# A change to a kernel

A Trainium2 kernel in Tile for eight cores. Each change is traced through the code before it is run; then its result is given, and at the end why.

## The inputs

From the reference program:

~~~python
D_MODEL = 1024
BATCH = 1
SEQ = 256
DEPTH = 4
N_MIXERS = 3
SB_HEADS = 16
SB_HEAD_DIM = D_MODEL // SB_HEADS
SB_BLOCK = 128
SSD_EXPAND = 2
SSD_D_INNER = SSD_EXPAND * D_MODEL
SSD_HEAD_DIM = 64
SSD_HEADS = SSD_D_INNER // SSD_HEAD_DIM
SSD_GROUPS = 8
SSD_HPG = SSD_HEADS // SSD_GROUPS
SSD_STATE = 128
SSD_CONV = 4
SSD_CHUNK = 128
SSD_CONV_DIM = SSD_D_INNER + 2 * SSD_GROUPS * SSD_STATE
SSD_IN_DIM = SSD_D_INNER + SSD_CONV_DIM + SSD_HEADS
SSD_NORM_GROUP = SSD_D_INNER // SSD_GROUPS
SC_WIDTH = 3
D_FF = 2816
RMS_EPS = 1e-6
N_SB_LAYERS = (DEPTH + 2) // 3
N_SSD_LAYERS = (DEPTH + 1) // 3
N_SC_LAYERS = DEPTH // 3
kernel_name = "hybrid_sb_ssd_shortconv_macaron"
_drawn_inputs = setup_float32
def setup_float32(seed: int = 0) -> dict:
    key = jax.random.key(0)
    ks = jax.random.split(key, 24)
    f32 = jnp.float32
    def wn(k, shape, fan_in):
        return jax.random.normal(k, shape, f32) * (fan_in ** -0.5)
    def gain(k, shape):
        return 1.0 + 0.01 * jax.random.normal(k, shape, f32)
    dt0 = jnp.exp(jax.random.uniform(ks[14], (N_SSD_LAYERS, SSD_HEADS), f32)
                  * (np.log(0.1) - np.log(0.001)) + np.log(0.001))
    dt_bias = dt0 + jnp.log(-jnp.expm1(-dt0))
    return {
        "x": jax.random.normal(ks[0], (BATCH, SEQ, D_MODEL), f32),
        "ffn1_norm": gain(ks[1], (DEPTH, D_MODEL)),
        "ffn1_w_gu": wn(ks[2], (DEPTH, D_MODEL, 2 * D_FF), D_MODEL),
        "ffn1_w_down": wn(ks[3], (DEPTH, D_FF, D_MODEL), D_FF),
        "mix_norm": gain(ks[4], (DEPTH, D_MODEL)),
        "ffn2_norm": gain(ks[5], (DEPTH, D_MODEL)),
        "ffn2_w_gu": wn(ks[6], (DEPTH, D_MODEL, 2 * D_FF), D_MODEL),
        "ffn2_w_down": wn(ks[7], (DEPTH, D_FF, D_MODEL), D_FF),
        "sb_w_qkv": wn(ks[8], (N_SB_LAYERS, D_MODEL, 3 * D_MODEL), D_MODEL),
        "sb_w_o": wn(ks[9], (N_SB_LAYERS, D_MODEL, D_MODEL), D_MODEL),
        "ssd_w_in": wn(ks[10], (N_SSD_LAYERS, D_MODEL, SSD_IN_DIM), D_MODEL),
        "ssd_conv_w": wn(ks[11], (N_SSD_LAYERS, SSD_CONV, SSD_CONV_DIM), SSD_CONV),
        "ssd_conv_b": 0.01 * jax.random.normal(ks[12], (N_SSD_LAYERS, SSD_CONV_DIM), f32),
        "ssd_dt_bias": dt_bias,
        "ssd_a_log": jnp.log(jax.random.uniform(ks[15], (N_SSD_LAYERS, SSD_HEADS), f32, 1.0, 16.0)),
        "ssd_d": gain(ks[16], (N_SSD_LAYERS, SSD_HEADS)),
        "ssd_norm": gain(ks[17], (N_SSD_LAYERS, SSD_D_INNER)),
        "ssd_w_out": wn(ks[18], (N_SSD_LAYERS, SSD_D_INNER, D_MODEL), SSD_D_INNER),
        "sc_w_in": wn(ks[19], (N_SC_LAYERS, D_MODEL, 3 * D_MODEL), D_MODEL),
        "sc_conv_w": wn(ks[20], (N_SC_LAYERS, SC_WIDTH, D_MODEL), SC_WIDTH),
        "sc_w_out": wn(ks[21], (N_SC_LAYERS, D_MODEL, D_MODEL), D_MODEL),
        "final_norm": gain(ks[22], (D_MODEL,)),
    }
def setup_float32(seed=0):
    import zlib
    import numpy as np
    out = dict(_drawn_inputs(seed))
    spreads = {}
    factors = {'ffn1_norm': 5.483,
     'mix_norm': 2.973,
     'ffn2_norm': 7.427,
     'ssd_conv_b': 26.811,
     'ssd_d': 64.0,
     'ssd_norm': 56.256,
     'final_norm': 31.819}
    for name, (base, spread) in spreads.items():
        noise = np.random.default_rng([zlib.crc32(name.encode()), seed]).standard_normal(out[name].shape)
        drawn = base * np.exp(spread * noise) if base else spread * noise
        out[name] = __import__('jax').numpy.asarray(drawn.astype(out[name].dtype))
    for name, factor in factors.items():
        out[name] = (out[name] * factor).astype(out[name].dtype)
    return out
def setup_inputs():
    return {k: jnp.asarray(v).astype(jnp.bfloat16) for k, v in setup_float32(0).items()}
~~~

## The kernel

This version passes the check below.

~~~python
import numpy as np
import ml_dtypes
import concourse.bass as bass
from concourse import mybir
ACT = mybir.ActivationFunctionType
OP = mybir.AluOpType
BF = mybir.dt.bfloat16
F32 = mybir.dt.float32
SH8 = ("core_a", "core_b", "hbm")
GROUPS = [list(range(8))]
EPS = 1e-6
NEG = -1.0e30
NSUB = 12
SILU, LNEXP = "silu_and_others", "natural_log_exp_and_others"
DEPTH = 4
def input_shard_spec():
    return {
        "ffn1_w_down": (None, SH8, None),
        "ffn2_w_down": (None, SH8, None),
        "sb_w_o": (None, SH8, None),
        "ssd_w_out": (None, SH8, None),
        "sc_w_out": (None, SH8, None),
    }
class Kern:
    def __init__(self, tc, ins, outs, stack):
        self.tc, self.nc, self.ins, self.out = tc, tc.nc, ins, outs[0]
        ent = stack.enter_context
        self.cst = ent(tc.tile_pool(name="cst", bufs=1))
        self.wp = ent(tc.tile_pool(name="wts", bufs=4))
        self.w1 = ent(tc.tile_pool(name="wts1", bufs=1))
        self.act = ent(tc.tile_pool(name="act", bufs=2))
        self.ps = ent(tc.tile_pool(name="psg", bufs=4, space=bass.MemoryType.PSUM))
        self.psd = ent(tc.tile_pool(name="psd", bufs=2, space=bass.MemoryType.PSUM))
        self.pss = ent(tc.tile_pool(name="pss", bufs=2, space=bass.MemoryType.PSUM))
        self.pid = self.nc.sync.partition_id()
        self.bulk = []
        self.hooks = {}
        self.idle = []
    def defer(self, name, fn):
        self.hooks.setdefault(name, []).append(fn)
    def hook(self, name):
        for fn in self.hooks.pop(name, []):
            fn()
    def load(self, out, in_):
        d = self.nc.sync.dma_start(out, in_)
        if len(self.bulk) >= DEPTH + 6:
            self.tc.add_manual_dep(
                d.ins,
                self.bulk[-DEPTH].ins.name,
                mybir.DependencyInfo(mybir.DependencyClass.Sync, mybir.DependencyReason.DATA),
                reason="few loads ahead of an exchange",
            )
        self.bulk.append(d)
    def const(self, name, arr, dt, eng=None):
        np_dt = ml_dtypes.bfloat16 if dt == BF else np.float32
        table = self.nc.inline_tensor(np.ascontiguousarray(arr.astype(np_dt)), name=name + "_tab")
        t = self.cst.tile(list(arr.shape), dt, name=name)
        (eng or self.nc.sync).dma_start(t[:], table[:])
        return t
    def bank(self, name):
        return self.ps.tile([128, 512], F32, name=name, tag="gu")
    def small(self, name):
        return self.pss.tile([128, 512], F32, name=name, tag="ss")
    def setup(self):
        nc, cst, ins, pid = self.nc, self.cst, self.ins, self.pid
        self.table(SILU)
        x = ins["x"]
        self.xtm = cst.tile([128, 2, 1024], BF, name="xtm")
        xown = cst.tile([128, 2, 128], BF, name="xown")
        grow = cst.tile([13, 128], BF, name="grow")
        grow0 = cst.tile([8, 128], BF, name="grow0")
        nc.scalar.dma_start(self.xtm[:, 0, :], x[0, 0:128, :])
        self.ident = self.const("ident", np.eye(128), BF, nc.scalar)
        self.identf = cst.tile([128, 128], F32, name="identf")
        nc.gpsimd.tensor_copy(self.identf[:], self.ident[:])
        nc.scalar.dma_start(grow0[:], ins["ffn1_norm"][0].rearrange("(k p) -> k p", p=128))
        w0 = self.load_ffn(1, 0)
        nc.scalar.dma_start(self.xtm[:, 1, :], x[0, 128:256, :])
        for n, key in enumerate(("ffn1_norm", "mix_norm", "ffn2_norm")):
            nc.sync.dma_start(grow[n * 4 : n * 4 + 4, :], ins[key][:, bass.ds(pid * 128, 128)])
        nc.sync.dma_start(grow[12:13, :], ins["final_norm"][bass.ds(pid * 128, 128)].unsqueeze(0))
        nc.sync.dma_start(
            xown[:], x[0].rearrange("(h t) f -> t h f", h=2)[:, :, bass.ds(pid * 128, 128)]
        )
        self.mhalf = cst.tile([128, 1], F32, name="mhalf")
        nc.vector.memset(self.mhalf[:], -0.5)
        self.ones_c = cst.tile([128, 1], BF, name="ones_c")
        nc.vector.memset(self.ones_c[:], 1.0 / 1024.0)
        self.ones_8 = cst.tile([8, 1], F32, name="ones_8")
        nc.vector.memset(self.ones_8[:], 1.0)
        self.ones_f = cst.tile([128, 128], F32, name="ones_f")
        nc.gpsimd.memset(self.ones_f[:], 1.0)
        self.ones_n = cst.tile([128, 128], BF, name="ones_n")
        nc.gpsimd.memset(self.ones_n[:], 1.0 / 256.0)
        self.ones_r = cst.tile([1, 128], BF, name="ones_r")
        nc.gpsimd.memset(self.ones_r[:], 1.0)
        self.eps = cst.tile([128, 1], F32, name="eps")
        nc.vector.memset(self.eps[:], EPS)
        self.ones_8f = cst.tile([8, 128], F32, name="ones_8f")
        nc.vector.memset(self.ones_8f[:], 1.0)
        self.q2 = [cst.tile([128, 2, 128], BF, name=f"q2_{h}") for h in range(2)]
        for h in range(2):
            nc.gpsimd.memset(self.q2[h][:], 0.0)
        self.raw = cst.tile([128, 4, 259], BF, name="raw")
        nc.gpsimd.memset(self.raw[:, :, 0:3], 0.0)
        self.chb = cst.tile([128, 258], F32, name="chb")
        nc.gpsimd.memset(self.chb[:, 0:2], 0.0)
        self.xg, self.recv, self.ssall = self.shared
        self.msg = [cst.tile([128, 8, 128], BF, name=f"msg{h}") for h in range(2)]
        self.xag = [cst.tile([128, 128], BF, name=f"xag{h}") for h in range(2)]
        self.ssrow = [cst.tile([1, 128], F32, name=f"ssrow{h}") for h in range(2)]
        self.xres = [cst.tile([128, 128], F32, name=f"xres{h}") for h in range(2)]
        self.xresg = [cst.tile([128, 128], F32, name=f"xresg{h}") for h in range(2)]
        self.ms0 = [None, None]
        p = self.pss.tile([128, 8], BF, name="pt_g0", tag="ss")
        nc.tensor.transpose(p[:], grow0[:], self.ident[0:8, 0:8])
        self.gain0 = cst.tile([128, 8], F32, name="gain0")
        nc.vector.tensor_copy(self.gain0[:], p[:])
        self.first_x(0)
        def own():
            p = self.pss.tile([128, 13], BF, name="pt_g", tag="ss")
            nc.tensor.transpose(p[:], grow[:], self.ident[0:13, 0:13])
            self.gown = cst.tile([128, 13], F32, name="gown")
            nc.vector.tensor_copy(self.gown[:], p[:])
            p = self.pss.tile([128, 2, 128], BF, name="pt_o", tag="ss")
            for h in range(2):
                nc.tensor.transpose(p[:, h, :], xown[:, h, :], self.ident[:])
            for h in range(2):
                nc.scalar.copy(self.xres[h][:], p[:, h, :])
                nc.vector.tensor_scalar(self.xresg[h][:], p[:, h, :], self.gcol(1), None, OP.mult)
        self.defer("G", lambda: (self.first_x(1), self.defer("G", own)))
        return w0
    def first_x(self, h):
        nc = self.nc
        p = self.ps.tile([128, 8, 128], BF, name="pt_x", tag="gu")
        for k in range(8):
            nc.tensor.transpose(p[:, k, :], self.xtm[:, h, k * 128 : (k + 1) * 128], self.ident[:])
        nc.vector.tensor_tensor(
            self.xg[h][:, 0:4, :], p[:, 0:4, :], self.gain0[:, 0:4].unsqueeze(2).to_broadcast([128, 4, 128]), OP.mult
        )
        nc.vector.tensor_tensor(
            self.xg[h][:, 4:8, :], p[:, 4:8, :], self.gain0[:, 4:8].unsqueeze(2).to_broadcast([128, 4, 128]), OP.mult
        )
        junk = self.act.tile([128, 1024], BF, name="junk", tag="junk", bufs=1)
        ms = self.act.tile([128, 1], F32, name="ms0", tag="ms0")
        nc.scalar.activation(junk[:], self.xtm[:, h, :], ACT.Square, accum_out=ms[:])
        self.ms0[h] = ms
    def gcol(self, s):
        col = 12 if s == NSUB else (s % 3) * 4 + s // 3
        return self.gown[:, col : col + 1]
    def load_late(self):
        nc, cst, ins, pid = self.nc, self.cst, self.ins, self.pid
        i = np.arange(128)
        self.ntri = self.const("ntri", -(i[:, None] > i[None, :]).astype(np.float32), BF)
        self.nones = self.const("nones", -np.ones((128, 128)), BF)
        neg = np.where(i[:, None] < i[None, :], 0.0, NEG)
        self.aneg = self.const("aneg", np.stack([neg] * 2, 1), BF)
    def load_ssd_params(self):
        nc, cst, ins, pid = self.nc, self.cst, self.ins, self.pid
        i = np.arange(128)
        self.triu = self.const("triu", (i[:, None] <= i[None, :]).astype(np.float32), F32)
        neg = np.where(i[:, None] <= i[None, :], 0.0, NEG)
        self.sneg = self.const("sneg", np.stack([neg] * 4, 1), BF)
        self.brow = cst.tile([1, 4, 128], BF, name="brow")
        r = self.srows = cst.tile([25, 128], BF, name="srows")
        cw = ins["ssd_conv_w"][0]
        cb = ins["ssd_conv_b"]
        nc.sync.dma_start(r[0:8, :], cw[:, bass.ds(pid * 256, 256)].rearrange("k (c p) -> k c p", c=2))
        nc.sync.dma_start(r[8:12, :], cw[:, bass.ds(2048 + pid * 128, 128)])
        nc.sync.dma_start(r[12:16, :], cw[:, bass.ds(3072 + pid * 128, 128)])
        nc.sync.dma_start(r[16:18, :], cb[0, bass.ds(pid * 256, 256)].rearrange("(c p) -> c p", c=2))
        nc.sync.dma_start(self.brow[:, 0:2, :], cb[:, bass.ds(pid * 256, 256)].rearrange("o (c p) -> o c p", c=2))
        nc.sync.dma_start(self.brow[:, 2, :], cb[:, bass.ds(2048 + pid * 128, 128)])
        nc.sync.dma_start(self.brow[:, 3, :], cb[:, bass.ds(3072 + pid * 128, 128)])
        nc.sync.dma_start(r[18:19, :], cb[:, bass.ds(2048 + pid * 128, 128)])
        nc.sync.dma_start(r[19:20, :], cb[:, bass.ds(3072 + pid * 128, 128)])
        nc.sync.dma_start(r[20:22, :], ins["ssd_norm"][0, bass.ds(pid * 256, 256)].rearrange("(c p) -> c p", c=2))
        nc.sync.dma_start(r[22:25, :], ins["sc_conv_w"][0, :, bass.ds(pid * 128, 128)])
        hr = self.hrow = cst.tile([1, 12], BF, name="hrow")
        for n, key in enumerate(("ssd_dt_bias", "ssd_a_log", "ssd_d")):
            nc.sync.dma_start(hr[:, n * 4 : n * 4 + 4], ins[key][:, bass.ds(pid * 4, 4)])
    def prep_ssd(self):
        nc, cst = self.nc, self.cst
        p = self.pss.tile([128, 25], BF, name="pt_s", tag="ss")
        nc.tensor.transpose(p[:], self.srows[:], self.ident[0:25, 0:25])
        self.sp = cst.tile([128, 25], F32, name="sparam")
        nc.vector.tensor_copy(self.sp[:], p[:])
        p = self.small("pt_h")
        nc.tensor.matmul(p[:, 0:12], self.ones_r[:], self.hrow[:], start=True, stop=True)
        self.hp = cst.tile([128, 12], F32, name="hparam")
        nc.vector.tensor_copy(self.hp[:], p[:, 0:12])
        self.nega = cst.tile([128, 4], F32, name="nega")
        nc.scalar.activation(self.nega[:], self.hp[:, 4:8], ACT.Exp)
        nc.vector.tensor_scalar(self.nega[:], self.nega[:], -1.0, None, OP.mult)
        self.dch = cst.tile([128, 2], F32, name="dch")
        for c in range(2):
            for e in range(2):
                nc.vector.tensor_copy(
                    self.dch[e * 64 : e * 64 + 64, c : c + 1],
                    self.hp[e * 64 : e * 64 + 64, 8 + 2 * c + e : 9 + 2 * c + e],
                )
        self.diag = cst.tile([128, 4, 4, 128], BF, name="diag")
        def one(c, k):
            col = (k * 2 + c) if c < 2 else (8 + (c - 2) * 4 + k)
            nc.gpsimd.tensor_scalar(
                self.diag[:, c, k, :], self.ident[:], self.sp[:, col : col + 1], None, OP.mult
            )
        self.dskip = cst.tile([128, 2, 128], BF, name="dskip")
        for c in range(2):
            nc.vector.tensor_scalar(self.dskip[:, c, :], self.ident[:], self.dch[:, c : c + 1], None, OP.mult)
        self.idle += [lambda c=c, k=k: one(c, k) for c in range(4) for k in range(4)]
    def load_ffn(self, which, layer):
        pid = self.pid
        gu = self.wp.tile([128, 8, 704], BF, name="wgu", tag="wgu")
        wd = self.wp.tile([128, 3, 1024], BF, name="wd", tag="wd")
        src = self.ins[f"ffn{which}_w_gu"][layer].rearrange("(k p) f -> p k f", p=128)
        for a in range(2):
            for kk in range(4):
                ks = slice(kk * 2, kk * 2 + 2)
                self.load(gu[:, ks, a * 352 : a * 352 + 352], src[:, ks, bass.ds(a * 2816 + pid * 352, 352)])
        sd = self.ins[f"ffn{which}_w_down"][layer]
        for m, n in ((0, 128), (1, 128), (2, 96)):
            self.load(wd[0:n, m, :], sd[m * 128 : m * 128 + n, :])
        return gu, wd
    def load_3(self, key, j, out_key):
        pid = self.pid
        w = self.w1.tile([128, 8, 384], BF, name="w3", tag="w3")
        src = self.ins[key][j].rearrange("(k p) f -> p k f", p=128)
        for n in range(3):
            for kk in range(2):
                ks = slice(kk * 4, kk * 4 + 4)
                self.load(w[:, ks, n * 128 : n * 128 + 128], src[:, ks, bass.ds(n * 1024 + pid * 128, 128)])
        wo = self.w1.tile([128, 1024], BF, name="wo", tag="wo")
        self.load(wo[:], self.ins[out_key][j])
        return w, wo
    def load_ssd(self):
        pid = self.pid
        w = self.w1.tile([128, 8, 772], BF, name="wssd")
        src = self.ins["ssd_w_in"][0].rearrange("(k p) f -> p k f", p=128)
        for dst, off, n in ((256, 2048, 256), (512, 4096, 128), (640, 5120, 128), (0, 0, 256)):
            for kk in range(2):
                ks = slice(kk * 4, kk * 4 + 4)
                self.load(w[:, ks, dst : dst + n], src[:, ks, bass.ds(off + pid * n, n)])
        self.load(w[:, :, 768:772], src[:, :, bass.ds(6144 + pid * 4, 4)])
        wo = self.w1.tile([128, 2, 1024], BF, name="wso")
        so = self.ins["ssd_w_out"][0].rearrange("(k p) f -> p k f", p=128)
        for k in range(2):
            self.load(wo[:, k, :], so[:, k, :])
        return w, wo
    def load_sub(self, s):
        layer, part = divmod(s, 3)
        if part != 1:
            return self.load_ffn(1 if part == 0 else 2, layer)
        if layer % 3 == 0:
            return self.load_3("sb_w_qkv", layer // 3, "sb_w_o")
        if layer % 3 == 1:
            return self.load_ssd()
        return self.load_3("sc_w_in", 0, "sc_w_out")
    def next_sem(self):
        s = self.cc.sems[self.sem_i]
        self.sem_i += 1
        return s
    def r_tok(self, h, p):
        nc = self.nc
        b = self.act.tile([128, 1], F32, name="rsq", tag="rsq")
        if self.ms0[h] is not None:
            nc.vector.tensor_scalar(b[:], self.ms0[h][:], 1.0 / 1024.0, EPS, OP.mult, OP.add)
            self.ms0[h] = None
        else:
            nc.tensor.matmul(p[:, 256:257], self.ssall[h][:], self.ones_8[:], start=True, stop=True)
            nc.vector.tensor_scalar(b[:], p[:, 256:257], EPS, None, OP.add)
        r = self.act.tile([128, 1], F32, name="rtok", tag="rtok", bufs=4)
        nc.gpsimd.tensor_tensor(r[:], b[:], self.mhalf[:], OP.pow)
        return r
    def r_both(self, h, p):
        nc = self.nc
        nc.tensor.matmul(p[:, 0:128], self.ones_8f[:], self.ssall[h][:], start=True, stop=True)
        nc.tensor.matmul(p[:, 128:129], self.ssall[h][:], self.ones_8[:], start=True, stop=True)
        return self.rsqrt(p[:, 0:129], 129, "rboth")
    def rsqrt(self, ms, n, tag):
        nc = self.nc
        r = self.act.tile([128, n], F32, name="rs", tag=tag)
        nc.scalar.activation(r[:], ms, ACT.Ln, bias=self.eps[:])
        nc.scalar.activation(r[:], r[:], ACT.Exp, scale=-0.5)
        return r
    def out_proj(self, h, s, parts, scale):
        nc = self.nc
        pd = [self.psd.tile([128, 4, 128], F32, name="pd", tag="pd") for _ in range(2)]
        n = len(parts)
        for i, (lhs, rhs, pre) in enumerate(parts):
            if pre is not None:
                pre()
            for f in range(8):
                nc.tensor.matmul(
                    pd[f // 4][:, f % 4, :],
                    lhs(f),
                    rhs,
                    start=i == 0 and f % 4 == 0,
                    stop=i == n - 1,
                    skip_group_check=True,
                )
        msg = self.msg[h]
        for b in range(2):
            nc.scalar.activation(msg[:, 4 * b : 4 * b + 2, :], pd[b][:, 0:2, :], ACT.Copy, scale=scale)
            nc.vector.tensor_scalar(msg[:, 4 * b + 2 : 4 * b + 4, :], pd[b][:, 2:4, :], scale, None, OP.mult)
        self.hook("S3")
        self.broadcast(self.recv[h], self.msg[h], rearrange="R p S f -> S p R f")
        keep = {}
        self.defer("S1", lambda: self.owner_sum(h, s, keep))
        self.defer("S2", lambda: self.owner_stats(h, s, keep))
    def broadcast(self, dst, src, **pattern):
        sem = self.next_sem()
        n = self.cc.remote_dma_broadcast_einops(dst[:], src[:], remote_sem=sem, **pattern)
        self.cc.wait_inc(sem, n, acquire=[dst[:]])
    def owner_sum(self, h, s, keep):
        nc = self.nc
        p = keep["p"] = self.small("psum")
        for k in range(8):
            nc.tensor.matmul(p[:, 0:128], self.ident[:], self.recv[h][:, k, :], start=k == 0, stop=k == 7)
        nc.vector.scalar_tensor_tensor(
            self.xag[h][:], p[:, 0:128], self.gcol(s + 1), self.xresg[h][:], OP.mult, OP.add
        )
        self.broadcast(self.xg[h], self.xag[h], repeat="R p f -> S p R f")
        def rest():
            nc.vector.tensor_tensor(self.xres[h][:], p[:, 0:128], self.xres[h][:], OP.add)
            sq = keep["sq"] = self.act.tile([128, 128], BF, name="sq", tag="sq")
            nc.scalar.activation(sq[:], self.xres[h][:], ACT.Square)
        self.defer("S1b", rest)
    def owner_stats(self, h, s, keep):
        self.hook("S1b")
        nc, p = self.nc, keep["p"]
        nc.tensor.matmul(p[0:1, 128:256], self.ones_c[:], keep["sq"][:], start=True, stop=True)
        nc.scalar.copy(self.ssrow[h][:], p[0:1, 128:256])
        self.broadcast(self.ssall[h], self.ssrow[h], repeat="R p f -> S (R p) f")
        if s + 2 <= NSUB:
            self.defer(
                "S3",
                lambda: nc.scalar.activation(self.xresg[h][:], self.xres[h][:], ACT.Copy, scale=self.gcol(s + 2)),
            )
    def proj(self, out, w, lo, n, h):
        for k in range(8):
            self.nc.tensor.matmul(out, w[:, k, lo : lo + n], self.xg[h][:, k, :], start=k == 0, stop=k == 7)
    def proj_tok(self, out, w, lo, n, h, mid=None):
        for k in range(8):
            if k == 4 and mid is not None:
                mid()
            self.nc.tensor.matmul(out, self.xg[h][:, k, :], w[:, k, lo : lo + n], start=k == 0, stop=k == 7)
    def rb(self, r, n):
        return r[:, 0:128].unsqueeze(1).to_broadcast([128, n, 128])
    def table(self, name):
        self.nc.scalar.preload_act_table_set(name)
    def ffn(self, h, s, w):
        nc = self.nc
        gu, wd = w
        sizes = (128, 128, 96)
        pg = self.bank("pgate")
        pr = self.small("pr")
        rs = []
        self.proj_tok(pg[:, 0:352], gu, 0, 352, h, lambda: rs.append(self.r_tok(h, pr)))
        r = rs[0]
        self.hook("G")
        pt = self.pss.tile([128, 3, 128], BF, name="pth", tag="ss")
        hs, ht, pu = [], [], []
        for m in range(3):
            hs.append(self.act.tile([128, 128], BF, name="hs", tag=f"hs{m}"))
            ht.append(self.act.tile([128, 128], BF, name="ht", tag=f"ht{m}"))
        def up(m):
            pu.append(self.bank("pup"))
            self.proj_tok(pu[m][:, 0 : sizes[m]], gu, 352 + m * 128, sizes[m], h)
        def mul(m):
            n = sizes[m]
            nc.vector.scalar_tensor_tensor(
                hs[m][:, 0:n], pu[m][:, 0:n], r[:], sg[:, m * 128 : m * 128 + n], OP.mult, OP.mult
            )
        def tr(m):
            n = sizes[m]
            nc.tensor.transpose(pt[0:n, m, :], hs[m][:, 0:n], self.ident[:])
            nc.scalar.copy(ht[m][0:n, :], pt[0:n, m, :])
        sg = self.act.tile([128, 352], F32, name="sg", tag="sg")
        nc.scalar.activation(sg[:], pg[:, 0:352], ACT.Silu, scale=r[:])
        up(0)
        mul(0)
        up(1)
        mul(1)
        self.hook("S1")
        tr(0)
        self.hook("S1b")
        up(2)
        mul(2)
        tr(1)
        pre = (None, lambda: (self.hook("S2"), tr(2)), None)
        parts = [
            (lambda f, m=m, n=n: wd[0:n, m, f * 128 : f * 128 + 128], ht[m][0:n, :], pre[m])
            for m, n in enumerate(sizes)
        ]
        self.out_proj(h, s, parts, 0.5)
        for fn in self.idle[:4]:
            fn()
        self.idle = self.idle[4:]
    def softplus(self, out, z, shape, tag):
        nc = self.nc
        a = self.act.tile(shape, F32, name="spa", tag=tag + "a")
        nc.scalar.activation(a[:], z, ACT.Abs)
        nc.scalar.activation(a[:], a[:], ACT.Exp, scale=-1.0)
        nc.scalar.activation(out, a[:], ACT.Ln, bias=1.0)
    def attention(self, h, s, w, st):
        nc = self.nc
        wqkv, wo = w
        if h == 0:
            self.table(LNEXP)
        p = self.bank("pqkv")
        pr = self.small("pr")
        rs = []
        def stats():
            nc.tensor.matmul(pr[:, 0:1], self.ssall[h][:], self.ones_8[:], start=True, stop=True)
            rs.append(self.rsqrt(pr[:, 0:1], 1, "ratt"))
        self.proj_tok(p[:, 0:384], wqkv, 0, 384, h, stats)
        r = rs[0]
        qk = self.act.tile([128, 256], BF, name="qk", tag="qk")
        v = self.act.tile([128, 128], BF, name="v", tag="v")
        nc.scalar.activation(qk[:], p[:, 0:256], ACT.Copy, scale=r[:])
        nc.vector.tensor_scalar(v[:], p[:, 256:384], r[:], None, OP.mult)
        yield
        if h == 0:
            self.hook("S1")
        pt = self.pss.tile([128, 2, 128], BF, name="ptq", tag="ss")
        for a in range(2):
            nc.tensor.transpose(pt[:, a, :], qk[:, a * 128 : a * 128 + 128], self.ident[:])
        q = self.q2[h]
        kt = self.act.tile([128, 128], BF, name="kt", tag="kt")
        for e in range(2):
            es = slice(e * 64, e * 64 + 64)
            nc.vector.tensor_scalar(q[es, e, :], pt[es, 0, :], 0.125, None, OP.mult)
        nc.scalar.copy(kt[:], pt[:, 1, :])
        st["k"].append(kt)
        st["v"].append(v)
        nb = h + 1
        n = 2 * nb
        pz = self.bank("pz").rearrange("p (b t) -> p b t", b=4)
        for kb in range(nb):
            o = pz[:, 2 * kb : 2 * kb + 2, :]
            nc.tensor.matmul(o, st["k"][kb][:], q[:], start=True, stop=kb < h)
            if kb == h:
                nc.tensor.matmul(o, self.ident[:], self.aneg[:], start=False, stop=True)
        if h == 0:
            self.hook("S2")
        l1 = self.act.tile([128, 4, 128], F32, name="l1", tag="l1")
        self.softplus(l1[:, 0:n, :], pz[:, 0:n, :], [128, n, 128], f"sp{n}")
        sp = self.act.tile([128, 4, 128], BF, name="spl", tag="spl")
        nc.vector.scalar_tensor_tensor(sp[:, 0:n, :], pz[:, 0:n, :], 0.0, l1[:, 0:n, :], OP.max, OP.add)
        lb = self.act.tile([128, 4, 128], F32, name="lb", tag="lb")
        nc.vector.scalar_tensor_tensor(lb[:, 0:n, :], pz[:, 0:n, :], 0.0, l1[:, 0:n, :], OP.min, OP.subtract)
        yield
        if h == 1:
            self.hook("S1")
        ptl = self.bank("ptl").rearrange("p (b t) -> p b t", b=4)
        for e in range(2):
            for kb in range(nb):
                o = ptl[:, kb * 2 + e, :]
                nc.tensor.matmul(o, self.ntri[:], sp[:, kb * 2 + e, :], start=True, stop=kb == h)
                if kb < h:
                    nc.tensor.matmul(o, self.nones[:], sp[:, 2 + e, :], start=False, stop=True)
        arg = self.act.tile([128, 4, 128], F32, name="arg", tag="arg")
        nc.vector.tensor_tensor(arg[:, 0:n, :], lb[:, 0:n, :], ptl[:, 0:n, :], OP.add)
        att = self.act.tile([128, 4, 128], BF, name="att", tag="att")
        nc.scalar.activation(att[:, 0:n, :], arg[:, 0:n, :], ACT.Exp)
        if h == 1 and s == 1:
            self.prep_ssd()
        if h == 1:
            self.table(SILU)
        yield
        po = self.bank("po")
        for e in range(2):
            for kb in range(nb):
                nc.tensor.matmul(
                    po[e * 64 : e * 64 + 64, 0:128],
                    st["v"][kb][:, e * 64 : e * 64 + 64],
                    att[:, kb * 2 + e, :],
                    start=kb == 0,
                    stop=kb == nb - 1,
                )
        if h == 1:
            self.hook("S2")
        ot = self.act.tile([128, 128], BF, name="ot", tag="ot")
        nc.vector.tensor_copy(ot[:], po[:, 0:128])
        self.out_proj(h, s, [(lambda f: wo[:, f * 128 : f * 128 + 128], ot[:], None)], 1.0)
        yield
    ATT_ORDER = (0, 0, 0, 1, 0, 1, 1, 1)
    def silu(self, out, v, tmp):
        nc = self.nc
        nc.scalar.activation(tmp, v, ACT.Exp, scale=-1.0)
        nc.scalar.activation(tmp, tmp, ACT.Ln, bias=1.0)
        nc.scalar.activation(tmp, tmp, ACT.Exp, scale=-1.0)
        nc.vector.tensor_tensor(out, v, tmp, OP.mult)
    def ssd(self, h, s, w, st):
        nc = self.nc
        win, wo = w
        t0 = 128 * h
        if h == 0:
            self.table(LNEXP)
        px = self.bank("px").rearrange("p (c t) -> p c t", c=4)
        pr = self.small("pr")
        for k in range(8):
            nc.tensor.matmul(pr[:, 264:268], self.xg[h][:, k, :], win[:, k, 768:772], start=k == 0, stop=k == 7)
        for c in (2, 3):
            self.proj(px[:, c, :], win, 256 + c * 128, 128, h)
        r = self.r_both(h, pr)
        for c in (0, 1):
            self.proj(px[:, c, :], win, 256 + c * 128, 128, h)
        dtr = self.act.tile([128, 4], F32, name="dtr", tag="dtr")
        nc.vector.scalar_tensor_tensor(dtr[:], pr[:, 264:268], r[:, 128:129], self.hp[:, 0:4], OP.mult, OP.add)
        tb = slice(3 + t0, 131 + t0)
        nc.vector.tensor_tensor(self.raw[:, 2:4, tb], px[:, 2:4, :], self.rb(r, 2), OP.mult)
        dl = self.act.tile([128, 4], F32, name="dl", tag="dl")
        self.softplus(dl[:], dtr[:], [128, 4], "spd")
        dt = self.act.tile([128, 4], F32, name="dt", tag="dt")
        nc.vector.scalar_tensor_tensor(dt[:], dtr[:], 0.0, dl[:], OP.max, OP.add)
        dta = self.act.tile([128, 4], F32, name="dta", tag="dta")
        nc.vector.tensor_tensor(dta[:], dt[:], self.nega[:], OP.mult)
        nc.vector.tensor_tensor(self.raw[:, 0:2, tb], px[:, 0:2, :], self.rb(r, 2), OP.mult)
        yield
        pc = self.bank("pc").rearrange("p (c t) -> p c t", c=4)
        xc = self.act.tile([128, 4, 128], BF, name="xc", tag="xc")
        ex = self.act.tile([128, 4, 128], F32, name="ex", tag="ex")
        def conv(cs):
            for c in cs:
                for k in range(4):
                    nc.tensor.matmul(
                        pc[:, c, :],
                        self.diag[:, c, k, :],
                        self.raw[:, c, t0 + k : t0 + k + 128],
                        start=k == 0,
                        stop=False,
                    )
                nc.tensor.matmul(pc[:, c, :], self.brow[:, c, :], self.ones_r[:], start=False, stop=True)
        pal = self.bank("pal").rearrange("p (c t) -> p c t", c=4)
        if h == 0:
            self.hook("S1")
        conv((2, 3))
        nc.tensor.matmul(pr[:, 272:276], self.triu[:], dta[:], start=True, stop=True)
        nc.tensor.matmul(pr[:, 276:280], self.ones_f[:], dta[:], start=True, stop=True)
        if h == 0:
            nc.tensor.matmul(pal[:], self.ident[:], self.sneg[:], start=True, stop=False, skip_group_check=True)
        for i in range(4):
            nc.tensor.matmul(
                pal[:, i, :],
                dta[:, i : i + 1].to_broadcast([128, 128]),
                self.triu[:],
                start=h == 1 and i == 0,
                stop=h == 0,
                skip_group_check=True,
            )
        ac = self.act.tile([128, 8], F32, name="ac", tag="ac")
        nc.vector.tensor_scalar(ac[:], pr[:, 272:280], -1.0, None, OP.mult)
        self.silu(xc[:, 2:4, :], pc[:, 2:4, :], ex[:, 2:4, :])
        if h == 1:
            ea = self.act.tile([128, 4, 128], F32, name="ea", tag="ea", bufs=1)
            nc.scalar.activation(ea[:], pal[:], ACT.Exp)
        conv((0, 1))
        if h == 1:
            nc.tensor.matmul(pal[:], self.ident[:], self.sneg[:], start=False, stop=True, skip_group_check=True)
        dec = self.act.tile([128, 4, 128], F32, name="dec", tag="dec")
        for i in range(4):
            nc.scalar.activation(dec[:, i, :], pal[:, i, :], ACT.Exp, bias=ac[:, i : i + 1])
        if h == 0:
            te = self.act.tile([128, 4], F32, name="te", tag="te")
            nc.vector.tensor_tensor(te[:], ac[:, 0:4], ac[:, 4:8], OP.subtract)
            nc.scalar.activation(te[:], te[:], ACT.Exp)
        self.silu(xc[:, 0:2, :], pc[:, 0:2, :], ex[:, 0:2, :])
        pz = self.bank("pzs")[:, 0:256].rearrange("p (c t) -> p c t", c=2)
        for c in range(2):
            self.proj(pz[:, c, :], win, c * 128, 128, h)
        zs = self.act.tile([128, 2, 128], F32, name="zs", tag="zs")
        zg = self.act.tile([128, 2, 128], F32, name="zg", tag="zg")
        if h == 0:
            self.hook("S2")
        yield
        pcb = self.bank("pcb")
        nc.tensor.matmul(pcb[:, 0:128], xc[:, 2, :], xc[:, 3, :], start=True, stop=True)
        nt = 3 if h == 0 else 2
        ptx = self.ps.tile([128, 3, 128], BF, name="ptx", tag="gu")
        for c in range(nt):
            nc.tensor.transpose(ptx[:, c, :], xc[:, c, :], self.ident[:])
        wt = self.act.tile([128, 4, 128], BF, name="wt", tag="wt")
        for c in range(2):
            nc.vector.tensor_tensor(
                wt[:, 2 * c : 2 * c + 2, :],
                dec[:, 2 * c : 2 * c + 2, :],
                pcb[:, 0:128].unsqueeze(1).to_broadcast([128, 2, 128]),
                OP.mult,
            )
        xd = self.act.tile([128, 4, 64], BF, name="xd", tag="xd")
        nc.vector.tensor_tensor(
            xd[:],
            ptx[:, 0:2, :].rearrange("p c (e d) -> p (c e) d", e=2),
            dt[:].unsqueeze(2).to_broadcast([128, 4, 64]),
            OP.mult,
        )
        if h == 1:
            ce = self.act.tile([128, 4, 128], BF, name="ce", tag="ce", bufs=1)
            nc.vector.tensor_tensor(ce[:], ea[:], xc[:, 3, :].unsqueeze(1).to_broadcast([128, 4, 128]), OP.mult)
        nc.vector.tensor_tensor(zs[:], pz[:], self.rb(r, 2), OP.mult)
        self.silu(zg[:], zs[:], ex[:, 0:2, :])
        py = self.bank("py")[:, 0:256].rearrange("p (c t) -> p c t", c=2)
        for c in range(2):
            nc.tensor.matmul(py[:, c, :], self.dskip[:, c, :], xc[:, c, :], start=True, stop=False, skip_group_check=True)
            for e in range(2):
                i = 2 * c + e
                o = py[e * 64 : e * 64 + 64, c, :]
                nc.tensor.matmul(o, xd[:, i, :], wt[:, i, :], start=False, stop=h == 0, skip_group_check=True)
                if h == 1:
                    nc.tensor.matmul(
                        o, st["s"][:, i * 64 : i * 64 + 64], ce[:, i, :], start=False, stop=True, skip_group_check=True
                    )
        y = self.act.tile([128, 2, 128], F32, name="y", tag="y")
        nc.vector.tensor_tensor(y[:], py[:], zg[:], OP.mult)
        ysq = self.act.tile([128, 2, 128], BF, name="ysq", tag="ysq")
        nc.scalar.activation(ysq[:], y[:], ACT.Square)
        if h == 1:
            self.hook("S1")
        yield
        pn = self.small("pn")
        for c in range(2):
            nc.tensor.matmul(pn[:, 0:128], self.ones_n[:], ysq[:, c, :], start=c == 0, stop=c == 1)
        rn = self.rsqrt(pn[:, 0:128], 128, "rn")
        if h == 0:
            bt = self.act.tile([128, 128], BF, name="bt", tag="bt", bufs=1)
            nc.scalar.copy(bt[:], ptx[:, 2, :])
        else:
            self.table(SILU)
        yn = self.act.tile([128, 2, 128], BF, name="yn", tag="yn")
        for c in range(2):
            nc.vector.scalar_tensor_tensor(yn[:, c, :], y[:, c, :], self.sp[:, 20 + c : 21 + c], rn[:], OP.mult, OP.mult)
        if h == 1:
            self.hook("S2")
        parts = [(lambda f, c=c: wo[:, c, f * 128 : f * 128 + 128], yn[:, c, :], None) for c in range(2)]
        self.out_proj(h, s, parts, 1.0)
        if h == 0:
            xte = self.act.tile([128, 4, 64], BF, name="xte", tag="xte", bufs=1)
            nc.vector.tensor_tensor(xte[:], xd[:], te[:].unsqueeze(2).to_broadcast([128, 4, 64]), OP.mult)
            pst = self.bank("pst")
            nc.tensor.matmul(pst[:, 0:256], bt[:], xte[:].rearrange("p a b -> p (a b)"), start=True, stop=True)
            st["s"] = self.act.tile([128, 256], BF, name="state", tag="state", bufs=1)
            nc.scalar.copy(st["s"][:], pst[:, 0:256])
        yield
    SSD_ORDER = (0, 0, 0, 1, 0, 1, 1, 1)
    def shortconv(self, h, s, w, st):
        nc = self.nc
        win, wo = w
        if h == 0:
            self.table(LNEXP)
        p = self.bank("psc")[:, 0:384].rearrange("p (c t) -> p c t", c=3)
        for c in range(3):
            self.proj(p[:, c, :], win, c * 128, 128, h)
        pr = self.small("pr")
        r = self.r_both(h, pr)
        self.hook("S1")
        t = self.act.tile([128, 3, 128], F32, name="tsc", tag="tsc")
        nc.vector.tensor_tensor(t[:], p[:], self.rb(r, 3), OP.mult)
        t0 = 128 * h
        nc.vector.tensor_tensor(self.chb[:, 2 + t0 : 130 + t0], t[:, 1, :], t[:, 2, :], OP.mult)
        u = self.act.tile([128, 128], F32, name="u", tag="u")
        nc.vector.tensor_scalar(u[:], self.chb[:, t0 : t0 + 128], self.sp[:, 22:23], None, OP.mult)
        for k in (1, 2):
            nc.vector.scalar_tensor_tensor(
                u[:], self.chb[:, t0 + k : t0 + k + 128], self.sp[:, 22 + k : 23 + k], u[:], OP.mult, OP.add
            )
        y = self.act.tile([128, 128], BF, name="ysc", tag="ysc")
        nc.vector.tensor_tensor(y[:], u[:], t[:, 0, :], OP.mult)
        self.hook("S2")
        if h == 1:
            self.table(SILU)
        self.out_proj(h, s, [(lambda f: wo[:, f * 128 : f * 128 + 128], y[:], None)], 1.0)
        yield
    SC_ORDER = (0, 1)
    def final_transpose(self, h):
        nc = self.nc
        pt = self.ps.tile([128, 1024], BF, name="ptf", tag="gu")
        for k in range(8):
            nc.tensor.transpose(pt[:, k * 128 : k * 128 + 128], self.xg[h][:, k, :], self.ident[:])
        return pt
    def final(self, h, pt):
        nc = self.nc
        r = self.r_tok(h, self.small("prf"))
        o = self.act.tile([128, 1024], BF, name="o", tag="o")
        nc.scalar.activation(o[:, 0:512], pt[:, 0:512], ACT.Copy, scale=r[:])
        nc.sync.dma_start(self.out[0, h * 128 : h * 128 + 128, 0:512], o[:, 0:512])
        nc.vector.tensor_scalar(o[:, 512:1024], pt[:, 512:1024], r[:], None, OP.mult)
        nc.sync.dma_start(self.out[0, h * 128 : h * 128 + 128, 512:1024], o[:, 512:1024])
    def run(self):
        w = {}
        w[0] = self.setup()
        plan = {0: [6], 1: [7], 2: [8], 3: [9], 5: [11], 7: [10]}
        w[1] = self.load_sub(1)
        self.load_late()
        w[2] = self.load_sub(2)
        w[3] = self.load_sub(3)
        self.load_ssd_params()
        w[4] = self.load_sub(4)
        w[5] = self.load_sub(5)
        for s in range(NSUB):
            layer, part = divmod(s, 3)
            if part != 1:
                for h in range(2):
                    self.ffn(h, s, w[s])
            else:
                fn, order = (
                    (self.attention, self.ATT_ORDER),
                    (self.ssd, self.SSD_ORDER),
                    (self.shortconv, self.SC_ORDER),
                )[layer % 3]
                st = {"k": [], "v": []}
                gens = [fn(h, s, w[s], st) for h in range(2)]
                for h in order:
                    next(gens[h])
            for n in plan.get(s, []):
                w[n] = self.load_sub(n)
        pt0 = self.final_transpose(0)
        self.hook("S1")
        self.hook("S2")
        self.final(0, pt0)
        self.final(1, self.final_transpose(1))
def kernel(tc, ins, outs):
    from contextlib import ExitStack
    eng = mybir.EngineType
    with ExitStack() as stack:
        k = Kern(tc, ins, outs, stack)
        shared_shapes = [([128, 8, 128], BF), ([128, 8, 128], BF), ([8, 128], F32)]
        bufs = [
            [k.cst.tile(shape, dt, name=f"sh{n}_{h}") for h in range(2)] for n, (shape, dt) in enumerate(shared_shapes)
        ]
        k.shared = bufs
        shared = [t[:] for pair in bufs for t in pair]
        with tc.collective(replica_groups=GROUPS, shared_outs=shared, sems=72) as cc:
            k.cc, k.sem_i = cc, 0
            with tc.manual_schedule(engines={eng.PE, eng.Activation, eng.DVE, eng.Pool, eng.SP}):
                k.run()
~~~

## The check

Each version is built for the chip and then run in the instruction-level simulator with its race detector on. The run must end, and the outputs must be finite and agree with the reference within bounds. A version can fail by a data race, a semaphore race, a deadlock, NaN or inf, wrong values, a read of memory that it has not written, or a refusal by the build. The simulator fills memory that was never written with NaN and refuses most reads of bytes that still belong to an earlier tile. Tile gives a tile its slot at its first write; tiles of one tag take their slots in the order in which the code first writes them, while other ready work may be reordered; a deadlock over slots is found when the kernel is built. The race detector takes semaphore waits and drains, with what follows from them, as order. Queue order serves between TensorE's matmuls and transposes, except in the row-tile case below; on another engine it does not order a compute instruction's write after an earlier compute instruction's read, whatever the distance. It also counts as data races, when nothing orders them, two engines on one PSUM bank and 32-partition quadrant, reads included; two matmuls from different row tiles of one tiling mode into one bank and quadrant; and two Pool instructions in which different Q7 cores both read or both write the same 16 partitions, the cores being counted from each operand's start partition. A wait on an engine's compute instruction covers its earlier compute instructions. Most reads of SBUF or PSUM bytes last written under another tensor's name are refused, padding included.

## Change 1, to the kernel above

~~~diff
--- before.py
+++ after.py
@@ -33,7 +33,7 @@
         self.psd = ent(tc.tile_pool(name="psd", bufs=2, space=bass.MemoryType.PSUM))
         self.pss = ent(tc.tile_pool(name="pss", bufs=2, space=bass.MemoryType.PSUM))
         self.pid = self.nc.sync.partition_id()
-        self.bulk = []
+        self.queue, self.issued, self.last = [], 0, {}
         self.hooks = {}
         self.idle = []
     def defer(self, name, fn):
@@ -42,20 +42,30 @@
         for fn in self.hooks.pop(name, []):
             fn()
     def load(self, out, in_):
-        d = self.nc.sync.dma_start(out, in_)
-        if len(self.bulk) >= DEPTH + 6:
-            self.tc.add_manual_dep(
-                d.ins,
-                self.bulk[-DEPTH].ins.name,
-                mybir.DependencyInfo(mybir.DependencyClass.Sync, mybir.DependencyReason.DATA),
-                reason="few loads ahead of an exchange",
-            )
-        self.bulk.append(d)
+        self.queue.append((out, in_))
+    def pump(self, n, after=None):
+        for out, in_ in self.queue[:n]:
+            d = self.nc.sync.dma_start(out, in_)
+            if after is not None:
+                self.tc.add_manual_dep(
+                    d.ins,
+                    after.ins.name,
+                    mybir.DependencyInfo(mybir.DependencyClass.Sync, mybir.DependencyReason.DATA),
+                    reason="exchanges go ahead of loads",
+                )
+                after = None
+        self.queue = self.queue[n:]
+        self.issued += n
+    def need(self, s):
+        self.pump(max(0, self.last[s] - self.issued))
     def const(self, name, arr, dt, eng=None):
         np_dt = ml_dtypes.bfloat16 if dt == BF else np.float32
         table = self.nc.inline_tensor(np.ascontiguousarray(arr.astype(np_dt)), name=name + "_tab")
         t = self.cst.tile(list(arr.shape), dt, name=name)
-        (eng or self.nc.sync).dma_start(t[:], table[:])
+        if eng is None:
+            self.load(t[:], table[:])
+        else:
+            eng.dma_start(t[:], table[:])
         return t
     def bank(self, name):
         return self.ps.tile([128, 512], F32, name=name, tag="gu")
@@ -74,7 +84,8 @@
         self.identf = cst.tile([128, 128], F32, name="identf")
         nc.gpsimd.tensor_copy(self.identf[:], self.ident[:])
         nc.scalar.dma_start(grow0[:], ins["ffn1_norm"][0].rearrange("(k p) -> k p", p=128))
-        w0 = self.load_ffn(1, 0)
+        w0 = self.load_sub(0)
+        self.pump(11)
         nc.scalar.dma_start(self.xtm[:, 1, :], x[0, 128:256, :])
         for n, key in enumerate(("ffn1_norm", "mix_norm", "ffn2_norm")):
             nc.sync.dma_start(grow[n * 4 : n * 4 + 4, :], ins[key][:, bass.ds(pid * 128, 128)])
@@ -165,20 +176,20 @@
         r = self.srows = cst.tile([25, 128], BF, name="srows")
         cw = ins["ssd_conv_w"][0]
         cb = ins["ssd_conv_b"]
-        nc.sync.dma_start(r[0:8, :], cw[:, bass.ds(pid * 256, 256)].rearrange("k (c p) -> k c p", c=2))
-        nc.sync.dma_start(r[8:12, :], cw[:, bass.ds(2048 + pid * 128, 128)])
-        nc.sync.dma_start(r[12:16, :], cw[:, bass.ds(3072 + pid * 128, 128)])
-        nc.sync.dma_start(r[16:18, :], cb[0, bass.ds(pid * 256, 256)].rearrange("(c p) -> c p", c=2))
-        nc.sync.dma_start(self.brow[:, 0:2, :], cb[:, bass.ds(pid * 256, 256)].rearrange("o (c p) -> o c p", c=2))
-        nc.sync.dma_start(self.brow[:, 2, :], cb[:, bass.ds(2048 + pid * 128, 128)])
-        nc.sync.dma_start(self.brow[:, 3, :], cb[:, bass.ds(3072 + pid * 128, 128)])
-        nc.sync.dma_start(r[18:19, :], cb[:, bass.ds(2048 + pid * 128, 128)])
-        nc.sync.dma_start(r[19:20, :], cb[:, bass.ds(3072 + pid * 128, 128)])
-        nc.sync.dma_start(r[20:22, :], ins["ssd_norm"][0, bass.ds(pid * 256, 256)].rearrange("(c p) -> c p", c=2))
-        nc.sync.dma_start(r[22:25, :], ins["sc_conv_w"][0, :, bass.ds(pid * 128, 128)])
+        self.load(r[0:8, :], cw[:, bass.ds(pid * 256, 256)].rearrange("k (c p) -> k c p", c=2))
+        self.load(r[8:12, :], cw[:, bass.ds(2048 + pid * 128, 128)])
+        self.load(r[12:16, :], cw[:, bass.ds(3072 + pid * 128, 128)])
+        self.load(r[16:18, :], cb[0, bass.ds(pid * 256, 256)].rearrange("(c p) -> c p", c=2))
+        self.load(self.brow[:, 0:2, :], cb[:, bass.ds(pid * 256, 256)].rearrange("o (c p) -> o c p", c=2))
+        self.load(self.brow[:, 2, :], cb[:, bass.ds(2048 + pid * 128, 128)])
+        self.load(self.brow[:, 3, :], cb[:, bass.ds(3072 + pid * 128, 128)])
+        self.load(r[18:19, :], cb[:, bass.ds(2048 + pid * 128, 128)])
+        self.load(r[19:20, :], cb[:, bass.ds(3072 + pid * 128, 128)])
+        self.load(r[20:22, :], ins["ssd_norm"][0, bass.ds(pid * 256, 256)].rearrange("(c p) -> c p", c=2))
+        self.load(r[22:25, :], ins["sc_conv_w"][0, :, bass.ds(pid * 128, 128)])
         hr = self.hrow = cst.tile([1, 12], BF, name="hrow")
         for n, key in enumerate(("ssd_dt_bias", "ssd_a_log", "ssd_d")):
-            nc.sync.dma_start(hr[:, n * 4 : n * 4 + 4], ins[key][:, bass.ds(pid * 4, 4)])
+            self.load(hr[:, n * 4 : n * 4 + 4], ins[key][:, bass.ds(pid * 4, 4)])
     def prep_ssd(self):
         nc, cst = self.nc, self.cst
         p = self.pss.tile([128, 25], BF, name="pt_s", tag="ss")
@@ -190,8 +201,6 @@
         self.hp = cst.tile([128, 12], F32, name="hparam")
         nc.vector.tensor_copy(self.hp[:], p[:, 0:12])
         self.nega = cst.tile([128, 4], F32, name="nega")
-        nc.scalar.activation(self.nega[:], self.hp[:, 4:8], ACT.Exp)
-        nc.vector.tensor_scalar(self.nega[:], self.nega[:], -1.0, None, OP.mult)
         self.dch = cst.tile([128, 2], F32, name="dch")
         for c in range(2):
             for e in range(2):
@@ -250,12 +259,15 @@
     def load_sub(self, s):
         layer, part = divmod(s, 3)
         if part != 1:
-            return self.load_ffn(1 if part == 0 else 2, layer)
-        if layer % 3 == 0:
-            return self.load_3("sb_w_qkv", layer // 3, "sb_w_o")
-        if layer % 3 == 1:
-            return self.load_ssd()
-        return self.load_3("sc_w_in", 0, "sc_w_out")
+            w = self.load_ffn(1 if part == 0 else 2, layer)
+        elif layer % 3 == 0:
+            w = self.load_3("sb_w_qkv", layer // 3, "sb_w_o")
+        elif layer % 3 == 1:
+            w = self.load_ssd()
+        else:
+            w = self.load_3("sc_w_in", 0, "sc_w_out")
+        self.last[s] = self.issued + len(self.queue)
+        return w
     def next_sem(self):
         s = self.cc.sems[self.sem_i]
         self.sem_i += 1
@@ -304,14 +316,16 @@
             nc.scalar.activation(msg[:, 4 * b : 4 * b + 2, :], pd[b][:, 0:2, :], ACT.Copy, scale=scale)
             nc.vector.tensor_scalar(msg[:, 4 * b + 2 : 4 * b + 4, :], pd[b][:, 2:4, :], scale, None, OP.mult)
         self.hook("S3")
-        self.broadcast(self.recv[h], self.msg[h], rearrange="R p S f -> S p R f")
+        self.broadcast(self.recv[h], self.msg[h], 2, rearrange="R p S f -> S p R f")
         keep = {}
         self.defer("S1", lambda: self.owner_sum(h, s, keep))
         self.defer("S2", lambda: self.owner_stats(h, s, keep))
-    def broadcast(self, dst, src, **pattern):
+    def broadcast(self, dst, src, loads, **pattern):
         sem = self.next_sem()
         n = self.cc.remote_dma_broadcast_einops(dst[:], src[:], remote_sem=sem, **pattern)
+        trig = self.cc.last_trigger
         self.cc.wait_inc(sem, n, acquire=[dst[:]])
+        self.pump(loads, trig)
     def owner_sum(self, h, s, keep):
         nc = self.nc
         p = keep["p"] = self.small("psum")
@@ -320,7 +334,7 @@
         nc.vector.scalar_tensor_tensor(
             self.xag[h][:], p[:, 0:128], self.gcol(s + 1), self.xresg[h][:], OP.mult, OP.add
         )
-        self.broadcast(self.xg[h], self.xag[h], repeat="R p f -> S p R f")
+        self.broadcast(self.xg[h], self.xag[h], 4, repeat="R p f -> S p R f")
         def rest():
             nc.vector.tensor_tensor(self.xres[h][:], p[:, 0:128], self.xres[h][:], OP.add)
             sq = keep["sq"] = self.act.tile([128, 128], BF, name="sq", tag="sq")
@@ -331,7 +345,7 @@
         nc, p = self.nc, keep["p"]
         nc.tensor.matmul(p[0:1, 128:256], self.ones_c[:], keep["sq"][:], start=True, stop=True)
         nc.scalar.copy(self.ssrow[h][:], p[0:1, 128:256])
-        self.broadcast(self.ssall[h], self.ssrow[h], repeat="R p f -> S (R p) f")
+        self.broadcast(self.ssall[h], self.ssrow[h], 0, repeat="R p f -> S (R p) f")
         if s + 2 <= NSUB:
             self.defer(
                 "S3",
@@ -464,8 +478,6 @@
         nc.vector.tensor_tensor(arg[:, 0:n, :], lb[:, 0:n, :], ptl[:, 0:n, :], OP.add)
         att = self.act.tile([128, 4, 128], BF, name="att", tag="att")
         nc.scalar.activation(att[:, 0:n, :], arg[:, 0:n, :], ACT.Exp)
-        if h == 1 and s == 1:
-            self.prep_ssd()
         if h == 1:
             self.table(SILU)
         yield
@@ -498,6 +510,8 @@
         t0 = 128 * h
         if h == 0:
             self.table(LNEXP)
+            nc.scalar.activation(self.nega[:], self.hp[:, 4:8], ACT.Exp)
+            nc.vector.tensor_scalar(self.nega[:], self.nega[:], -1.0, None, OP.mult)
         px = self.bank("px").rearrange("p (c t) -> p c t", c=4)
         pr = self.small("pr")
         for k in range(8):
@@ -691,15 +705,19 @@
         w = {}
         w[0] = self.setup()
         plan = {0: [6], 1: [7], 2: [8], 3: [9], 5: [11], 7: [10]}
+        self.load_late()
         w[1] = self.load_sub(1)
-        self.load_late()
+        self.pump(14)
+        self.load_ssd_params()
         w[2] = self.load_sub(2)
         w[3] = self.load_sub(3)
-        self.load_ssd_params()
         w[4] = self.load_sub(4)
         w[5] = self.load_sub(5)
         for s in range(NSUB):
             layer, part = divmod(s, 3)
+            self.need(s)
+            if s == 2:
+                self.prep_ssd()
             if part != 1:
                 for h in range(2):
                     self.ffn(h, s, w[s])
~~~

### Trace

1. The diff, hunk by hunk.
 - `__init__`: `bulk` becomes `queue`, `issued`, `last`.
 - `load` only appends. `pump` issues on `nc.sync`, with a Sync dependency on the first load of a batch. `need` pumps up to `last[s]`. `const` without an engine goes through the queue.
 - `setup`: `load_sub(0)`, then `pump(11)`.
 - `load_ssd_params`: fourteen DMAs into `srows`, `brow` and `hrow` become queued.
 - `prep_ssd`: the two `nega` operations leave.
 - `load_sub` records `last[s]`.
 - `out_proj`, `broadcast`, `owner_sum`, `owner_stats`: pumps of 2, 4 and 0 loads after an exchange.
 - `attention`: the `prep_ssd` call leaves. `ssd`: the `nega` operations arrive.
 - `run`: `load_late` moves ahead of `load_sub(1)`, then `pump(14)`. The parameters are queued before `load_sub(2)`. `need(s)` is called, and `prep_ssd` runs at `s == 2`.

2. First trips of the queue. `load_ffn` appends 2*4 + 3 = 11 entries, so `last[0] = 0 + 11`. `pump(11)` issues all eleven, giving `issued = 11` and an empty queue. `load_late` adds 3 (`ntri`, `nones`, `aneg`). `load_3` adds 6 + 1 = 7. `last[1] = 11 + 10 = 21`. `pump(14)` slices ten entries and issues ten, but `self.issued += n` makes 25 where 21 were really issued.

3. Does the surplus of 4 make a later `need` stop early? `last[s] = self.issued + len(self.queue)` is taken from the same inflated counter, so every later entry carries the same surplus. The parameters add 14 and `w[2]` adds 11: `last[2] = 25 + 25 = 50`. Then `last[3] = 61`; `load_ssd` has 8 + 1 + 2 = 11, so `last[4] = 72`; `last[5] = 83`. A pump overshoots only when it empties the queue. At that moment every recorded load has been issued, and a negative difference becomes 0 through `max(0, ...)`. Entries recorded afterwards start from the new counter. The miscount is harmless.

4. A middle trip. In a ffn sublayer each half pumps 2 in `out_proj`, and each owner sum pumps 4. Whatever s=0 and s=1 have issued, `need(2)` pumps `50 - issued`, so every parameter and all of `w[2]` are issued before `prep_ssd` and `ffn`. `w[6]` joins after s=0 and `w[7]` after s=1, both behind `w[5]`. Each `need(s)` precedes the first read in code order. For the last trips, `w[11]` is queued after s=5 and `w[10]` after s=7. 11 must therefore be issued ahead of 10, which the FIFO does, and nothing remains afterwards to be read unissued.

5. Are the moved constants written before their first reads? `ntri`, `nones` and `aneg` are issued by `pump(14)`, before `attention`. `triu` and `sneg` sit in front of the fourteen parameter rows: that is two more entries than step 2's sort of count allowed for. Correction to step 3: `load_ssd_params` adds 2 + 14 = 16, so `last[2] = 52`, and the later values rise by 2. The counter is computed, not a literal, so nothing depends on it. `srows` rows 0:8, 8:12, 12:16, 16:18, 18, 19, 20:22 and 22:25 cover all 25. `hrow` gets 3*4 = 12 columns, and `brow` all four blocks.

6. Can deferred writing upset slot order? The tag `wgu` has 4 slots. First writes follow the FIFO: 0, 2, 3, 5, then 6, 8, 9, 11. Tile 6 takes the slot of 0 and is queued after all code of s=0; 8 follows s=2, 9 follows s=3, 11 follows s=5. `wd` goes the same way. Tag `w3` with one slot takes 1, 7, 10, queued after s=1 and s=7 respectively. In each case the earlier tile's readers come earlier in the code than the write that needs the slot.

7. Can the trigger dependency close a cycle? `trig = self.cc.last_trigger` is taken after the broadcast call, and the load is emitted later still, so the edge points backwards in code order. A load stalled on SP waits for earlier work, such as weight readers or a trigger, never for something behind it. With `loads` 0, or an empty queue, the loop adds no edge. The definition of `last_trigger` is not printed. Loads left without that edge still get Tile's dependencies on their own tiles.

8. `prep_ssd` at s=2: is a PSUM slot of tag `ss` still held? It asks for `pt_s` and `pt_h` from two slots. In attention, the half-0 `psum` tile is made by `hook("S1")` at h == 1 and last read through `owner_stats` in `hook("S2")` at h == 1. `pr` and `ptq` are read earlier. Half 1's owner work is only deferred at that point, so its `psum` does not yet exist. Both slots come free from earlier reads. `pt_s` and `pt_h` are read by VectorE copies right after, before `ffn` asks for `pr`.

9. Engines and tables. What remains in `prep_ssd` is TensorE, VectorE and the deferred Pool list, so no activation runs under the SILU set. The `Exp` now follows `self.table(LNEXP)` in `ssd` at h == 0. The Trainium skill states that an activation whose function is missing from the active set gives wrong values without a fault; here the set holding exp is chosen one line earlier. `nega` is written by ScalarE, negated by VectorE, and first read in `dta`, later in the same stage. `self.hp` dates from s=2. Tile orders each handoff.

10. Does the Pool work still finish? `self.idle` receives 16 functions before s=2's first `ffn`. Four run per call: 8 in s=2 and 8 in s=3. All 16 blocks of `diag` are written before `conv` in s=4. `dskip` is written in `prep_ssd` itself.

11. DMA completion: the order of the reordered loads on the SP queue cannot be relied on as their order of completion, since the Trainium skill says completion is not FIFO per issuing engine. Readers go through tile dependencies to each load, and no line relies on one load standing for another.

12. Weighing. No fault survives: the inflated counter cancels, slots follow code order, and the parameters precede `prep_ssd`. The riskiest new access is `prep_ssd` reading `srows` and `hrow`, closed by `self.need(s)` just before it. The remaining doubt is the unprinted `last_trigger`. The forecast is a pass.

Verdict before the run: it passes the check (chance of passing: 88 in 100).

### Result

The version passed the check.

## Why change 1 passed

A near version deadlocked:

~~~text
concourse.bass_interp.DeadlockException: Deadlock detected!
Tile pt_s_737 (needed by I-738, InstMatmult from kernel.py::196) is waiting for a slot of tag 'ss' of pool 'pss' (bufs=2); all of that tag's slots are held by psum_719, pth_690.
If the tiles on a line above must be live at the same time, raise bufs= for their tag or give some of them another tag.
Core 0, ins I-740, InstTensorCopy from kernel.py::198 deadlocked waiting for instruction I-738, InstMatmult from kernel.py::196 to complete in instruction I-740
Core 0, ins I-742, InstMatmult from kernel.py::200 deadlocked waiting for instruction I-738, InstMatmult from kernel.py::196 to start in instruction I-742
[cut]
~~~

From that version to this one:

~~~diff
--- before.py
+++ after.py
@@ -718,5 +718,5 @@
             self.need(s)
             if s == 2:
-                self.defer("S1b", self.prep_ssd)
+                self.prep_ssd()
             if part != 1:
                 for h in range(2):
~~~

The weakest place is the new site of `prep_ssd`: `pt_s` and `pt_h` take tag `ss` of `pss`, which has two slots. `if s == 2: self.prep_ssd()` runs before `ffn`. By then attention's half-0 `psum` has had its last read, through `hook("S2")` at `h == 1`, and half 1's `owner_sum` is only deferred. Both slots can come free from reads earlier in the code.

The near version wrote `self.defer("S1b", self.prep_ssd)`. Inside `ffn`, `hook("S1")` first writes `psum` and `tr(0)` first writes `pt` (named `pth`); then `hook("S1b")` asks for `pt_s`. `psum` is still to be read by `rest` and `owner_stats`, and `pth` is written and read again by `tr(1)` and `tr(2)`, all behind `prep_ssd` in the code. The message names exactly these holders, `psum_719` and `pth_690`, with `pt_s_737` waiting. The check states that tiles of one tag are first written in code order; the message shows that a slot stays held while its tile still has accesses to come.

The moved `Exp` on `nega` runs under the set that `self.table(LNEXP)` chooses one line earlier in `ssd`, and `need(s)` issues the parameter loads before `prep_ssd` reads them.

The trace in hindsight. Step 8 decided it: it lists the `ss` holders at s=2 and finds them done. Step 3's "The parameters add 14" is false: `triu` and `sneg` make it 16, so `last[2] = 52`, and the later values are 63, 74 and 85. Step 5 corrects this. Step 4's "`50 - issued`" carries the same error and should be 52. Neither matters, since the counter is computed from the queue.

Step 12 named the `srows` and `hrow` reads as the riskiest access, although the near version shows the `ss` slots were closer to failing. Step 7 rested on the unprinted `last_trigger`; the passing run settles that doubt for the checker, not for a chip.

To carry over. When a helper that allocates PSUM tiles moves to another call site or into a hook, list which tiles of its tag are live at that point and whether their last reads come before or after it in the code.
